# A change to a kernel

A Trainium2 kernel in raw Bass. Each change is traced through the code before it is run; then its result is given, and at the end why.

## The inputs

From the reference program:

~~~python
D_MODEL = 2048
BATCH = 1
SEQ = 256
DEPTH = 1
DEC_BATCH = 8
DEC_SEQ = 8
PAST_LEN = 2048
PAGE_SIZE = 128
E_A = D_MODEL // 2
HA = 4
DA = E_A // HA
CHUNK = 128
HB = 4
E_B = D_MODEL // 2
DV = E_B // HB
DK = DV // 2
K_B = HB * DK
GATE_RANK = 16
GATE_TAU = 16.0
GLA_CHUNK = 16
PLE_DIM = 256
EPS = 1e-6
SPLIT_SIZES = (E_A, E_A, E_A, K_B, K_B, E_B, E_B, GATE_RANK, D_MODEL, D_MODEL)
N_IN = sum(SPLIT_SIZES)
kernel_name = "hybrid_gmlp_gla_gated_merge_step"
_drawn_inputs = setup_inputs
def setup_inputs(seed: int = 0) -> dict:
    key = jax.random.key(seed)
    ks = jax.random.split(key, 20)
    f32 = jnp.float32
    nrm = lambda k, shape, scale: jax.random.normal(k, shape, f32) * scale
    return {
        "x_prompt": nrm(ks[0], (BATCH, SEQ, D_MODEL), 1.0),
        "x_sample": nrm(ks[1], (DEC_BATCH, DEC_SEQ, D_MODEL), 1.0),
        "p_prompt": nrm(ks[2], (DEPTH, BATCH, SEQ, PLE_DIM), 1.0),
        "p_sample": nrm(ks[3], (DEPTH, DEC_BATCH, DEC_SEQ, PLE_DIM), 1.0),
        "state_gla": nrm(ks[4], (DEPTH, DEC_BATCH, HB, DK, DV), 0.5),
        "g_pre": 1.0 + nrm(ks[5], (DEPTH, D_MODEL), 0.05),
        "w_in": nrm(ks[6], (DEPTH, D_MODEL, N_IN), D_MODEL ** -0.5),
        "g_v": 1.0 + nrm(ks[7], (DEPTH, E_A), 0.05),
        "w_s": nrm(ks[8], (DEPTH, HA, CHUNK, CHUNK), CHUNK ** -0.5),
        "b_s": 1.0 + nrm(ks[9], (DEPTH, HA, CHUNK), 0.1),
        "w_a2": nrm(ks[10], (DEPTH, GATE_RANK, K_B), GATE_RANK ** -0.5),
        "b_a": nrm(ks[11], (DEPTH, K_B), 0.1),
        "g_o": 1.0 + nrm(ks[12], (DEPTH, HB, DV), 0.05),
        "w_pa": nrm(ks[13], (DEPTH, E_A, D_MODEL), E_A ** -0.5),
        "w_pb": nrm(ks[14], (DEPTH, E_B, D_MODEL), E_B ** -0.5),
        "w_o": nrm(ks[15], (DEPTH, D_MODEL, D_MODEL), D_MODEL ** -0.5),
        "g_post": 1.0 + nrm(ks[16], (DEPTH, D_MODEL), 0.05),
        "w_pg": nrm(ks[17], (DEPTH, D_MODEL, D_MODEL), D_MODEL ** -0.5),
        "w_pe": nrm(ks[18], (DEPTH, PLE_DIM, D_MODEL), PLE_DIM ** -0.5),
    }
def setup_inputs(seed=0):
    import zlib
    import numpy as np
    out = dict(_drawn_inputs(seed))
    spreads = {}
    factors = {}
    for name, (base, spread) in spreads.items():
        noise = np.random.default_rng([zlib.crc32(name.encode()), seed]).standard_normal(out[name].shape)
        drawn = base * np.exp(spread * noise) if base else spread * noise
        out[name] = __import__('jax').numpy.asarray(drawn.astype(out[name].dtype))
    for name, factor in factors.items():
        out[name] = (out[name] * factor).astype(out[name].dtype)
    return out
~~~

## The kernel

This version passes the check below. Parts that the changes do not touch are left out, as marked.

~~~python
from contextlib import ExitStack, contextmanager
import concourse.bass as bass
import numpy as np
from concourse import mybir
F32, F32R, I32 = mybir.dt.float32, mybir.dt.float32r, mybir.dt.int32
ACT = mybir.ActivationFunctionType
ALU = mybir.AluOpType
P = 128
D = 2048
SEQ, CHUNK = 256, 128
DEC_B, DEC_L = 8, 8
DEC = DEC_B * DEC_L
T = SEQ + DEC
EA = EB = D // 2
HA, HB = 4, 4
DV, DK = EB // HB, EB // HB // 2
RANK, TAU, EPS = 16, 16.0, 1e-6
PLE = 256
KX = D // P
KE = EA // P
UK = 8
BLK = 32
NBLK = SEQ // BLK
MID = BLK // 2 - 1
GRP = 4
S_K = 0
S_Q = S_K + HB
S_V = S_Q + HB
S_ZB = S_V + KE
S_VA = S_ZB + KE
S_ZA = S_VA + KE
S_U = S_ZA + KE
S_GATE = S_U + KE
S_WO = S_GATE + 3 * KX
S_PE = S_WO + KX
S_PG = S_PE + 2
STEPS = S_PG + KX
UNITS = 2 * STEPS
C_GPRE, C_GV, C_GO, C_BA, C_GPOST, C_PARAMS = 0, KX, KX + KE, KX + 2 * KE, KX + 2 * KE + HB, 2 * KX + 2 * KE + HB
C_ID, C_ONE, C_ATT, C_ATS, C_RESET, C_CONSTS = 0, P, 2 * P, 3 * P, 3 * P + DEC, 3 * P + DEC + T
class Tally:
    def __init__(self, sem, value=0):
        self.sem, self.base, self.k = sem, value, 0
    @property
    def value(self):
        return self.base + self.k
    def up(self, ins):
        ins.then_inc(self.sem, 1)
        self.k += 1
    def next(self, eng, n=1):
        self.k += n
        eng.wait_ge(self.sem, self.value)
@contextmanager
def repeat(eng, n, per):
    starts = {t: t.value for t in per}
    with eng.Fori(0, n) as i:
        for t, by in per.items():
            t.base, t.k = starts[t] + by * i, 0
        yield i
        for t, by in per.items():
            assert t.k == by, (t.sem, t.k, by)
    for t, by in per.items():
        t.base, t.k = starts[t] + by * n, 0
def build(nc, A, O):
    ctx = ExitStack()
    with ctx:
        XC = 8
        XB = KX // XC
        def sem(name):
            return ctx.enter_context(nc.semaphore(name))
        KB = 1024
        start = -(-nc.sbuf_base // 64) * 64
        SMALL = 19 * KB + 256
        total = 188 * KB + SMALL
        ctx.enter_context(nc.sbuf_tensor("arena", [P, (total + start - nc.sbuf_base + 3) // 4 + 1], F32))
        def at(name, off, shape, dtype=F32):
            assert off + int(np.prod(shape[1:])) * 4 <= total, name
            return nc.alloc_sbuf_tensor_at(name, shape, dtype, offset=start + off)
        W0, XG0, M0, Y0, X0, C0 = 0, 48 * KB, 88 * KB, 128 * KB, 168 * KB, 188 * KB
        TB = T * 4
# ... lines 81 to 101 left out
        wa2 = at("w_a2_sb", M0 + 7 * slot, [2 * RANK, HB * DK])
# ... lines 103 to 113 left out
        r_o = at("r_o", M0 + 6 * slot, [P, HB, T])
        mhi = at("m_hi", M0, [P, KX, T], F32R)
        mlo = at("m_lo", M0 + 20 * KB, [P, KX, T], F32R)
        vx_t = at("v_stacked_rows", Y0, [P, 2, EB], F32R)
        kx_t = at("k_stacked_rows", Y0 + 8 * KB, [P, 2, HB * DK], F32R)
        v_ts = at("v_tokens_dec", Y0 + 12 * KB, [DEC, EB])
        att_s = at("att_dec", Y0 + 16 * KB, [DEC, HB, DEC])
        st = at("state", Y0 + 17 * KB, [P, HB, DV])
        v_t = at("v_tokens", Y0 + 21 * KB, [P, 2, EB])
        kd_t = at("kd_tokens", Y0 + 29 * KB, [P, 2, HB * DK])
        att0 = at("att0", Y0 + 33 * KB, [P, HB, SEQ])
        att1 = at("att1", Y0 + 37 * KB, [P, HB, P])
        wr_raw = at("w_alr_raw", Y0 + 25 * KB, [P, KX, RANK])
        wr = at("w_alr_parts", Y0 + 26 * KB, [P, KX, 2 * RANK], F32R)
        s0 = at("state_dec", Y0 + 24 * KB, [P, 4, HB, DV])
        o_sq = at("o_sq", Y0, [P, HB, 2, T])
# ... lines 130 to 139 left out
        off = C0
        small = {}
        for name, shape in (("params", [P, C_PARAMS]), ("consts", [P, C_CONSTS]), ("w_s_t", [P, HA, CHUNK]),
                            ("w_s_dec", [DEC, HA, DEC]), ("b_s_sb", [P, HA, CHUNK]), ("decays", [P, HB, 2 * NBLK + 8]),
                            ("r_tok", [P, T]), ("tmp", [P, 4, T]), ("sig", [P, 2, T]), ("warm", [P, 8])):
            small[name] = at(name, off, shape)
            off += -(-int(np.prod(shape[1:])) * 4 // 32) * 32
        par, con, wst, wsb, bs = (small[n] for n in ("params", "consts", "w_s_t", "w_s_dec", "b_s_sb"))
        decays, r_tok, tmp, sig = (small[n] for n in ("decays", "r_tok", "tmp", "sig"))
        ident, ones = con[:, C_ID:C_ID + P], con[:, C_ONE:C_ONE + P]
        def col(c, i):
            return par[:, c + i:c + i + 1]
        bank = [ctx.enter_context(nc.psum_tensor(f"bank{b}", [P, 512], F32)) for b in range(8)]
        VT_BANKS = ((6, 7), (2, 3), (6, 7))
        OP_BANKS = ((6, 7), (2, 3))
        PE_BANKS = ((4, 5, 6, 7), (0, 1, 2, 3), (4, 5, 6, 7), (0, 1, 2, 3))
        VAT_BANKS = ((2, 3), (6, 7), (2, 3))
        O_NORM = tuple(S_ZA + 5 + 2 * h for h in range(HB))
        D64, D128, DDEC = NBLK, NBLK + 4, NBLK + 5
        PG_BANKS = (6, 7)
        NORM_BANK = 3
        H_WITH = (0, 3, 6, 10, KX)
        x_loaded = [sem(f"x_loaded{c}") for c in range(XC)]
        par_loaded, consts_loaded, alrw_loaded = sem("par_loaded"), sem("consts_loaded"), sem("alrw_loaded")
        raw_loaded = [sem(f"raw_loaded{q}") for q in range(4)]
        hi_ready = sem("hi_ready")
        lo_ready = sem("lo_ready")
        units_used = sem("units_used")
        acc_read = sem("acc_read")
        alr_hi, alr_lo = sem("alr_hi"), sem("alr_lo")
        x_rounded, x_split = sem("x_rounded"), sem("x_split")
        alr_done, alr_ready = sem("alr_done"), sem("alr_ready")
        squared = sem("squared")
        sq_ready = sem("sq_ready")
        o_squared = sem("o_squared")
        sum_done = sem("sum_done")
        var_ready = sem("var_ready")
        r_ready = sem("r_ready")
        logits_done = sem("logits_done")
        absneg_ready, softplus_ready = sem("absneg_ready"), sem("softplus_ready")
        spans_ready, exps_ready = sem("spans_ready"), sem("exps_ready")
        decays_kept, gla_in = sem("decays_kept"), sem("gla_in")
        att_zeroed, att_done, att_masked = sem("att_zeroed"), sem("att_done"), sem("att_masked")
        att_copied = sem("att_copied")
        kdt_done, kdt_copied = sem("kdt_done"), sem("kdt_copied")
        vt_done, vt_copied = sem("vt_done"), sem("vt_copied")
        x_hi_parts, x_lo_parts = sem("stacked_rounded"), sem("stacked_split")
        xt_done, xt_copied = sem("stacked_transposed"), sem("stacked_copied")
        ps_done, ps_copied = sem("prompt_state_done"), sem("prompt_state_copied")
        op_done, op_copied = sem("o_prompt_done"), sem("o_prompt_copied")
        kv_done, st_ready = sem("kv_done"), sem("st_ready")
# ... lines 191 to 197 left out
        sig_done = sem("sig_done")
# ... lines 199 to 202 left out
        m_full, m_rounded, m_split = sem("m_full"), sem("m_rounded"), sem("m_split")
        p_loaded, p_rounded, p_split = sem("p_loaded"), sem("p_rounded"), sem("p_split")
        xr_loaded = [sem(f"xr_loaded{c}") for c in range(4)]
        pe_read = sem("pe_read")
        sum_last, hn_ready, h_full, h_rounded, h_split = sem("sum_last"), sem("hn_ready"), sem("h_full"), sem("h_rounded"), sem("h_split")
        out_ready, out_stored = sem("out_ready"), sem("out_stored")
        dve_own, act_own, pool_own = sem("dve_own"), sem("act_own"), sem("pool_own")
        block = ctx.enter_context(nc.Block())
        @block.sync
        def _(sp):
            def load_x(c):
                sp.dma_start(x_sb[:, XB * c:XB * c + XB, :], A["x_t"][:, XB * c:XB * c + XB, :])\
                  .then_inc(x_loaded[c], 16)
            def load_unit(q):
                sp.dma_start(raw[:, q], A["w_units"][q]).then_inc(raw_loaded[q], 16)
            for half in range(2):
                for c in range(XC // 2):
                    load_x(XC // 2 * half + c)
                load_unit(2 * half)
                load_unit(2 * half + 1)
            with sp.Fori(1, UNITS // 4) as i:
                for q in range(4):
                    sp.wait_ge(lo_ready, 4 * i + (q - 3))
                    sp.dma_start(raw[:, q], A["w_units"][4 * i + q]).then_inc(raw_loaded[q], 16)
        @block.scalar
        def _(act):
            sig_t, m_full_t, out_t = Tally(sig_done), Tally(m_full), Tally(out_ready)
            def copy_o_prompt(n):
                act.wait_ge(op_done, n + 1)
                for c in range(2):
                    i = 4 * n + 2 * c
                    act.activation(o_sb[:, i:i + 2, 0:SEQ],
                                   bank[OP_BANKS[n][c]][:, :].rearrange("p (i t) -> p i t", i=2), ACT.Copy)\
                       .then_inc(op_copied, 1)
            def split_hi(s, i=None):
                for half in range(2):
                    q = 2 * (s % 2) + half
                    turn = 16 * ((s + 2) // 2 + 1)
                    used = 2 * (s + 2) + half - 3
                    act.wait_ge(raw_loaded[q], turn if i is None else 16 * i + turn)
                    act.wait_ge(units_used, used if i is None else 4 * i + used)
                    act.activation(whi[:, q], raw[:, q], ACT.Copy).then_inc(hi_ready, 1)
            act.dma_start(par[:, :], A["params"]).then_inc(par_loaded, 16)
            act.dma_start(wr_raw[:], A["w_alr"]).then_inc(alrw_loaded, 16)
            act.wait_ge(par_loaded, 16)
            for k in range(KX):
                if k == XB:
                    act.wait_ge(alrw_loaded, 16)
                    act.activation(wr[:, :, 0:RANK], wr_raw[:], ACT.Copy).then_inc(alr_hi, 1)
                if k % XB == 0:
                    act.wait_ge(x_loaded[k // XB], 16)
                act.activation(xhi[:, k, :], x_sb[:, k, :], ACT.Copy, scale=col(C_GPRE, k)).then_inc(x_rounded, 1)
                if k % 8 == 7:
                    for q in (k // 8 * 2, k // 8 * 2 + 1):
                        act.wait_ge(raw_loaded[q], 16)
                        act.activation(whi[:, q], raw[:, q], ACT.Copy).then_inc(hi_ready, 1)
                    if k == 7:
                        for dst, name in ((con, "consts"), (wst, "w_s_t"), (wsb, "w_s_dec"), (bs, "b_s_rows")):
                            act.dma_start(dst[:], A[name]).then_inc(consts_loaded, 16)
                        for n in range(2):
                            act.dma_start(wa2[RANK * n:RANK * n + RANK, :], A["w_a2"]).then_inc(consts_loaded, 16)
            def root(n, out, x):
                act.wait_ge(var_ready, n)
                act.activation(out, x, ACT.Sqrt).then_inc(r_ready, 1)
            for s in range(S_K, S_V):
                split_hi(s)
                if s == S_K:
                    act.activation(squares[:, 8:16, :], x_sb[:, 8:16, :], ACT.Square).then_inc(squared, 1)
                if s == S_K + 1:
                    root(1, r_tok[:, :], tmp[:, 0, :])
                if s == S_Q:
                    act.wait_ge(absneg_ready, 1)
                    act.activation(cum[:], cum[:], ACT.Exp).then_inc(act_own, 1)
                    act.wait_ge(act_own, 1)
                    act.activation(cum[:], cum[:], ACT.Ln, bias=1.0).then_inc(softplus_ready, 1)
            act.wait_ge(spans_ready, 4)
            act.activation(q_dec[:], cum[:], ACT.Exp, scale=1 / TAU).then_inc(exps_ready, 1)
            act.activation(k_mid[:], q_mid[:], ACT.Exp, scale=-1 / TAU).then_inc(exps_ready, 1)
            act.wait_ge(exps_ready, 2)
            act.activation(q_mid[:], q_mid[:], ACT.Exp, scale=1 / TAU).then_inc(exps_ready, 1)
            act.activation(k_dec[:], k_dec[:], ACT.Exp, scale=1 / TAU).then_inc(exps_ready, 1)
            with repeat(act, KE // 2, {}) as i:
                for b in range(2):
                    split_hi(S_V + b, i)
            def sigmoid(s):
                act.wait_ge(acc_read, s + 1)
                sig_t.up(act.activation(sig[:, s % 2, :], tmp[:, s % 2, :], ACT.Sigmoid))
            def copy_banks(dst, banks, rows, done):
                for c, b in enumerate(banks):
                    act.activation(dst[:, 512 * c:512 * c + 512], bank[b][0:rows, :], ACT.Copy).then_inc(done, 1)
            for t, s in enumerate(range(S_ZB, S_VA)):
                split_hi(s)
                sigmoid(s)
                if t == 0:
                    act.wait_ge(att_done, 1)
                    act.wait_ge(att_masked, 3)
                    for sub in range(2):
                        r0, r1 = 2 * BLK * sub, 2 * BLK * sub + BLK
                        part = bank[6][:, :].rearrange("p (c h t) -> p c h t", c=2, h=HB)
                        for c, dst in enumerate((att0, att1)):
                            act.activation(dst[r0:r1, :, r1:r1 + BLK], part[r0:r1, c, :, BLK * sub:BLK * sub + BLK],
                                           ACT.Copy).then_inc(att_copied, 1)
                    part = bank[7][:, :].rearrange("p (c h t) -> p c h t", c=2, h=HB)
                    for c, dst in enumerate((att0, att1)):
                        act.activation(dst[0:64, :, 64:P], part[0:64, c, :, :], ACT.Copy).then_inc(att_copied, 1)
                    act.activation(att0[:, :, P:SEQ], bank[2][:, :].rearrange("p (h t) -> p h t", h=HB), ACT.Copy)\
                       .then_inc(att_copied, 1)
                if t == 1:
                    v_new = v_sb[:, :, SEQ:T].rearrange("p i (b t) -> p i b t", t=DEC_L)
                    k_new = k_dec[:, :, SEQ:T].rearrange("p i (b t) -> p i b t", t=DEC_L)
                    for n in (0, 2):
                        act.activation(v_x[:, :, :, n, :].bitcast(F32R), v_new, ACT.Copy).then_inc(x_hi_parts, 1)
                    for n in (0, 1):
                        act.activation(k_x[:, :, :, n, :].bitcast(F32R), k_new, ACT.Copy).then_inc(x_hi_parts, 1)
                    act.wait_ge(kdt_done, 1)
                    copy_banks(kd_t[:].rearrange("p c n -> p (c n)"), (4, 5), P, kdt_copied)
# ... lines 319 to 334 left out
            def root_o(h):
                root(3 + h, r_o[:, h, :], r_o[:, h, :])
            def load_s0(b):
                act.dma_start(s0[:, b % 4], A["s0"][b].rearrange("h d v -> d h v")).then_inc(s0_loaded[b % 4], 16)
            def finish(b):
                act.wait_ge(st_ready, HB * (b + 1))
                act.dma_start(O["st_dec"][b].rearrange("h d v -> d h v"), s0[:, b % 4]).then_inc(s0_stored[b % 4], 16)
# ... lines 342 to 352 left out
            for b, s in enumerate(range(S_ZA, S_U)):
# ... lines 354 to 357 left out
                if b == 0:
                    finish(6)
                    act.wait_ge(o_done, DEC_B)
                    act.activation(o_sb[:, :, SEQ:T], bank[6][:, :].rearrange("p (i t) -> p i t", t=DEC),
                                   ACT.Copy).then_inc(o_copied, 1)
                if b == 1:
                    finish(7)
# ... lines 365 to 378 left out
            for j, s in enumerate(range(S_U, S_GATE)):
                split_hi(s)
                act.wait_ge(y_full, j + 1)
                act.activation(yhi[0][:, j, :], tmp[:, 2 + j % 2, :], ACT.Copy).then_inc(y_rounded, 1)
                act.wait_ge(yb_full, j + 1)
                act.activation(yhi[1][:, j, :], o_sb[:, j, :], ACT.Copy, scale=col(C_GO, j)).then_inc(y_rounded, 1)
                if s in O_NORM:
                    root_o(O_NORM.index(s))
            with repeat(act, KX // 2, {sig_t: 4, m_full_t: 2}) as i:
                for b in range(2):
                    for g in range(3):
                        n = 3 * b + g
                        for half in range(2):
# ... lines 392 to 395 left out
                            act.wait_ge(units_used, 12 * i + used)
                            act.activation(whi[:, q], raw[:, q], ACT.Copy).then_inc(hi_ready, 1)
                        if g < 2:
                            act.wait_ge(acc_read, 6 * i + (S_GATE + n + 1))
                            sig_t.up(act.activation(sig[:, g, :], tmp[:, g, :], ACT.Sigmoid))
                        else:
                            m_full_t.next(act)
                            act.activation(mhi[:, 2 * i + b, :], tmp[:, 2, :], ACT.Copy).then_inc(m_rounded, 1)
            act.wait_ge(units_used, 2 * S_WO)
            act.dma_start(p_raw[:], A["p_t"]).then_inc(p_loaded, 16)
            for c in range(4):
                act.dma_start(h_sb[:, 4 * c:4 * c + 4, :], A["x_t"][:, 4 * c:4 * c + 4, :]).then_inc(xr_loaded[c], 16)
            for b in range(2):
                split_hi(S_WO + b)
            act.wait_ge(p_loaded, 16)
            act.activation(p_hi[:], p_raw[:], ACT.Copy).then_inc(p_rounded, 1)
            with repeat(act, KX // 2 - 1, {}) as i:
                for b in range(2):
                    split_hi(S_WO + 2 + b, i)
            act.activation(small["warm"][0:1, 0:1], par[0:1, 0:1], ACT.Sqrt, scale=0.0).then_inc(act_own, 1)
            root(3 + HB, r_tok[:, :], r_tok[:, :])
            for n in range(4):
                act.wait_ge(units_used, 2 * S_PE + n + 1)
                for c in range(4):
                    act.activation(pe_out[:, 4 * n + c, :], bank[PE_BANKS[n][c]][:, 0:T], ACT.Copy).then_inc(pe_read, 1)
                act.wait_ge(raw_loaded[n], 16 * (S_PG // 2 + 1))
                act.activation(whi[:, n], raw[:, n], ACT.Copy).then_inc(hi_ready, 1)
                for k in range(H_WITH[n], H_WITH[n + 1]):
                    act.wait_ge(h_full, k + 1)
                    act.activation(mhi[:, k, :], h_sb[:, k, :], ACT.Copy).then_inc(h_rounded, 1)
            def last_gate(s, b, i=None, used=None, at_=None):
                used = used or 2 * s + 2
                act.wait_ge(units_used, used if i is None else 4 * i + used)
                sig_t.up(act.activation(sig[:, b, :], bank[at_ or b][:, 0:T], ACT.Sigmoid))
            def store(j):
                out_t.next(act)
                act.dma_start(O["y"][:, j, :], pe_out[:, j, :]).then_inc(out_stored, 16)
            for j in range(2):
                split_hi(S_PG + j)
                last_gate(S_PG + j, j, used=2 * S_PG + 3 + j, at_=PG_BANKS[j])
            with repeat(act, KX // 2 - 2, {sig_t: 2, out_t: 2}) as i:
                for b in range(2):
                    split_hi(S_PG + 2 + b, i)
                    last_gate(S_PG + 2 + b, b, i)
                    store(2 * i + b)
            for j in range(KX - 2, KX):
                last_gate(S_PG + j, j % 2)
                store(j - 2)
            store(KX - 2)
            store(KX - 1)
            act.wait_ge(out_stored, 16 * KX)
            act.wait_ge(cv_stored, 16)
        @block.vector
        def _(dve):
            own = Tally(dve_own)
            acc_t = Tally(acc_read)
            sig_t = Tally(sig_done, 2 * KE)
            m_full_t, m_round_t = Tally(m_full), Tally(m_rounded)
            out_t = Tally(out_ready)
            st_t = Tally(st_ready)
            def then(ins):
                own.up(ins)
                dve.wait_ge(dve_own, own.value)
            def low(q, ready, used):
                dve.wait_ge(hi_ready, ready)
                dve.wait_ge(units_used, used)
                dve.tensor_tensor(wlo[:, q], raw[:, q], whi[:, q].bitcast(F32), ALU.subtract).then_inc(lo_ready, 1)
            def split_lo(s, i=None):
                for half in range(2):
                    u = 2 * (s + 2) + half
                    low(2 * (s % 2) + half, *((u + 1, u - 3) if i is None else (4 * i + (u + 1), 4 * i + (u - 3))))
            def sums(s, i=None, by=4):
                dve.wait_ge(units_used, 2 * s + 2 if i is None else by * i + (2 * s + 2))
            def variance(out, src, n):
                then(dve.tensor_scalar(out, src, 1.0 / n, EPS, ALU.mult, ALU.add))
                dve.reciprocal(out, out).then_inc(var_ready, 1)
            dve.wait_ge(par_loaded, 16)
            for k in range(KX):
                if k == XB:
                    dve.wait_ge(alr_hi, 1)
                    dve.tensor_tensor(wr[:, :, RANK:2 * RANK], wr_raw[:], wr[:, :, 0:RANK].bitcast(F32),
                                      ALU.subtract).then_inc(alr_lo, 1)
                dve.wait_ge(x_rounded, k + 1)
                dve.scalar_tensor_tensor(xlo[:, k, :], x_sb[:, k, :], col(C_GPRE, k), xhi[:, k, :].bitcast(F32),
                                         ALU.mult, ALU.subtract).then_inc(x_split, 1)
                if k % 8 == 7:
                    for q in (k // 8 * 2, k // 8 * 2 + 1):
                        dve.wait_ge(hi_ready, q + 1)
                        dve.tensor_tensor(wlo[:, q], raw[:, q], whi[:, q].bitcast(F32), ALU.subtract)\
                           .then_inc(lo_ready, 1)
            dve.wait_ge(consts_loaded, 16 * 6)
            r = r_tok[:, :]
            for s in range(S_K, S_V):
# ... lines 489 to 545 left out
            def gate_input(s, n):
                sums(s)
                if n >= 2:
                    dve.wait_ge(gate_ready, n - 1)
                acc_t.up(dve.tensor_tensor(tmp[:, s % 2, :], bank[s % 2][:, 0:T], r, ALU.mult))
            for t, s in enumerate(range(S_ZB, S_VA)):
                split_lo(s)
                gate_input(s, t)
                if t == 0:
                    dve.wait_ge(att_zeroed, 3)
                    dve.wait_ge(att_done, 1)
                    mask = con[:, C_ATT:C_ATT + P].bitcast(I32)
# ... lines 558 to 575 left out
            def variance_o(h):
                dve.wait_ge(sum_done, 3)
                variance(r_o[:, h, :], bank[4 + h][:, 0:T], DV)
            def new_state(b):
                dve.wait_ge(kv_done, b + 1)
                dve.wait_ge(o_done, b + 1)
                for h in range(HB):
                    kv = bank[4 + h // 2][:, DV * (h % 2):DV * (h % 2) + DV]
                    st_t.up(dve.scalar_tensor_tensor(s0[:, b % 4, h, :], s0[:, b % 4, h, :],
                                                     decays[:, h, DDEC + b:DDEC + b + 1], kv, ALU.mult, ALU.add))
# ... lines 586 to 591 left out
            for b, s in enumerate(range(S_ZA, S_U)):
# ... lines 593 to 606 left out
                if b >= 4:
# ... lines 608 to 610 left out
                    for c in range(2):
                        i = 2 * (b - 4) + c
                        h = i // 2
                        dve.tensor_tensor(sp_sb[:, i, 0:SEQ].rearrange("p (c t) -> p c t", t=CHUNK),
                                          bank[2 + c][:, 0:SEQ].rearrange("p (c t) -> p c t", t=CHUNK),
                                          bs[:, h:h + 1, :].to_broadcast([P, 2, CHUNK]), ALU.add).then_inc(sp_read, 1)
                        dve.tensor_tensor(sp_sb[:, i, SEQ:T].rearrange("p (c t) -> p c t", t=DEC_L),
                                          bank[2 + c][:, SEQ:T].rearrange("p (c t) -> p c t", t=DEC_L),
                                          bs[:, h:h + 1, 0:DEC_L].to_broadcast([P, DEC_B, DEC_L]), ALU.add)\
                           .then_inc(sp_read, 1)
            def y_low(j):
                dve.wait_ge(y_rounded, 2 * j + 1)
                dve.tensor_tensor(ylo[0][:, j, :], tmp[:, 2 + j % 2, :], yhi[0][:, j, :].bitcast(F32), ALU.subtract)\
                   .then_inc(y_split, 1)
                dve.wait_ge(y_rounded, 2 * j + 2)
                dve.scalar_tensor_tensor(ylo[1][:, j, :], o_sb[:, j, :], col(C_GO, j), yhi[1][:, j, :].bitcast(F32),
                                         ALU.mult, ALU.subtract).then_inc(y_split, 1)
            dve.wait_ge(gate_ready, 2 * KE)
            for j, s in enumerate(range(S_U, S_GATE)):
# ... lines 630 to 637 left out
                if j >= 2:
                    dve.wait_ge(y_split, 2 * j - 2)
                dve.wait_ge(acc_read, acc_t.value)
                dve.tensor_tensor(tmp[:, 2 + j % 2, :], tmp[:, j % 2, :], za_gate[:, j, :], ALU.mult).then_inc(y_full, 1)
                if j:
# ... lines 643 to 645 left out
            dve.wait_ge(y_split, 2 * KE)
            with repeat(dve, KX // 2, {acc_t: 6, sig_t: 4, own: 2, m_full_t: 2, m_round_t: 2}) as i:
                for b in range(2):
                    for g in range(3):
# ... lines 650 to 658 left out
                    acc_t.up(dve.tensor_tensor(tmp[:, 3, :], bank[3][:, 0:T], sig[:, 1, :], ALU.mult))
                    dve.wait_ge(acc_read, acc_t.value)
                    m_full_t.up(dve.tensor_tensor(tmp[:, 2, :], tmp[:, 2, :], tmp[:, 3, :], ALU.add))
                    m_round_t.next(dve)
                    dve.tensor_tensor(mlo[:, 2 * i + b, :], tmp[:, 2, :], mhi[:, 2 * i + b, :].bitcast(F32),
                                      ALU.subtract).then_inc(m_split, 1)
                    dve.wait_ge(m_split, 2 * i + (b + 1))
            def wo_sums(s, i=None, j=None):
                u = 2 * (s + 2)
                q = 2 * (s % 2)
                low(q, *((u + 1, u - 3) if i is None else (4 * i + (u + 1), 4 * i + (u - 3))))
                sums(s, i)
                acc_t.up(dve.tensor_copy(mo_sb[:, j, :], bank[s % 2][:, 0:T]))
                if s != S_WO + KX - 1:
                    low(q + 1, *((u + 2, u - 2) if i is None else (4 * i + (u + 2), 4 * i + (u - 2))))
            for b in range(2):
                wo_sums(S_WO + b, None, b)
            dve.wait_ge(p_rounded, 1)
            dve.tensor_tensor(p_lo[:], p_raw[:], p_hi[:].bitcast(F32), ALU.subtract).then_inc(p_split, 1)
            with repeat(dve, KX // 2 - 2, {acc_t: 2}) as i:
                for b in range(2):
                    wo_sums(S_WO + 2 + b, i, 2 * i + (2 + b))
            for b in range(2):
                wo_sums(S_WO + KX - 2 + b, None, KX - 2 + b)
            dve.wait_ge(acc_read, acc_t.value)
            dve.tensor_tensor(tmp[:, 0, :], mo_sb[:, KX - 1, :], mo_sb[:, KX - 1, :], ALU.mult).then_inc(sum_last, 1)
            low(3, 2 * S_PE + 4, 2 * S_PE)
            dve.wait_ge(sum_done, 4)
            variance(r_tok[:, :], bank[NORM_BANK][:, 0:T], D)
            AHEAD = 4
            def h_norm(k):
                dve.scalar_tensor_tensor(mo_sb[:, k, :], mo_sb[:, k, :], col(C_GPOST, k), r, ALU.mult, ALU.mult)\
                   .then_inc(hn_ready, 1)
            for n in range(4):
                if n == 0:
                    dve.wait_ge(r_ready, 3 + HB)
                    dve.wait_ge(sum_last, 1)
                    for k in range(AHEAD):
                        h_norm(k)
                low(n, 2 * S_PG + n + 1, 2 * S_PE + n + 1)
                for k in range(H_WITH[n], H_WITH[n + 1]):
                    if k + AHEAD < KX:
                        h_norm(k + AHEAD)
                    dve.wait_ge(h_rounded, k + 1)
                    dve.tensor_tensor(mlo[:, k, :], h_sb[:, k, :], mhi[:, k, :].bitcast(F32), ALU.subtract)\
                       .then_inc(h_split, 1)
            def output(j, b):
                sig_t.next(dve)
                acc_t.up(dve.tensor_tensor(tmp[:, b, :], sig[:, b, :], pe_out[:, j, :], ALU.mult))
                dve.wait_ge(acc_read, acc_t.value)
                out_t.up(dve.tensor_tensor(pe_out[:, j, :], tmp[:, b, :], h_sb[:, j, :], ALU.add))
                dve.wait_ge(out_ready, out_t.value)
            for j in range(2):
                split_lo(S_PG + j)
                output(j, j)
            with repeat(dve, KX // 2 - 2, {sig_t: 2, acc_t: 2, out_t: 2}) as i:
                for b in range(2):
                    split_lo(S_PG + 2 + b, i)
                    output(2 * i + (b + 2), b)
            for j in range(KX - 2, KX):
                output(j, j % 2)
        @block.gpsimd
        def _(pool):
            own = Tally(pool_own)
            def then(ins):
                own.up(ins)
                pool.wait_ge(pool_own, own.value)
            for x in (att0, att1, att_s):
                pool.memset(x[:], 0.0).then_inc(att_zeroed, 1)
            for c in range(2):
                if c == 0:
                    for n in range(XC // 2):
                        pool.wait_ge(x_loaded[n], 16)
                    then(pool.tensor_tensor(squares[:, 0:8, :], x_sb[:, 0:8, :], x_sb[:, 0:8, :], ALU.mult))
                else:
                    pool.wait_ge(squared, 1)
                for w in (4, 2):
                    a = 8 * c
                    then(pool.tensor_tensor(squares[:, a:a + w, :], squares[:, a:a + w, :],
                                            squares[:, a + w:a + 2 * w, :], ALU.add))
            pool.tensor_tensor(squares[:, 0:2, :], squares[:, 0:2, :], squares[:, 8:10, :], ALU.add).then_inc(sq_ready, 1)
            pool.wait_ge(consts_loaded, 16 * 6)
            for w, n in ((wst, CHUNK), (wsb, DEC)):
                pool.affine_select(out=w[:], in_=w[:], compare_op=ALU.is_ge, fill=0.0, base=0,
                                   pattern=[[0, HA], [1, n]], channel_multiplier=-1).then_inc(ws_masked, 1)
            pool.wait_ge(acc_read, S_V)
            pool.wait_ge(decays_kept, 2)
            for x, y in ((k_dec, k_sb), (q_dec, q_sb), (k_mid, k_sb), (q_mid, q_sb)):
                pool.tensor_tensor(x[:], x[:], y[:], ALU.mult).then_inc(gla_in, 1)
            blk_k = k_dec[:, :, 0:SEQ].rearrange("p h (c t) -> p h c t", t=BLK)
            blk_q = q_dec[:, :, 0:SEQ].rearrange("p h (c t) -> p h c t", t=BLK)
            def decayed(out, x, d0, d1=None, step=1, positions=BLK):
                if d0 is None:
                    return pool.tensor_copy(out, x)
                n = 1 if d1 is None else len(range(d0, d1, step))
                by = decays[:, :, d0:(d0 + 1 if d1 is None else d1):step]
                if n == 1:
                    return pool.tensor_tensor(out, x, by.to_broadcast([P, HB, positions]), ALU.mult)
                by = by.rearrange("p h (c o) -> p h c o", o=1).to_broadcast([P, HB, n, positions])
                return pool.tensor_tensor(out, x, by, ALU.mult)
# ... lines 759 to 773 left out
            def add_squares(x, first, last):
                if first:
                    then(pool.tensor_tensor(v_sum[:, :], x, x, ALU.mult))
                else:
                    then(pool.tensor_tensor(v_sq[:, :], x, x, ALU.mult))
                    add = pool.tensor_tensor(v_sum[:, :], v_sum[:, :], v_sq[:, :], ALU.add)
                    if last:
                        add.then_inc(sq_ready, 1)
                    else:
                        then(add)
            def gate(n, out):
                pool.wait_ge(sig_done, n + 1)
                pool.tensor_tensor(out, tmp[:, n % 2, :], sig[:, n % 2, :], ALU.mult).then_inc(gate_ready, 1)
            for t in range(KE):
                gate(t, zb_gate[:, t, :])
            for c in range(KE):
                pool.wait_ge(acc_read, S_VA + c + 1)
                add_squares(va_sb[:, c, :], c == 0, c == KE - 1)
            for b in range(KE):
# ... lines 793 to 808 left out
            for j in range(KE):
                pool.wait_ge(r_ready, 3 + j // 2)
                then(pool.tensor_tensor(o_sb[:, j, :], o_sb[:, j, :], r_o[:, j // 2, :], ALU.mult))
                pool.tensor_tensor(o_sb[:, j, :], o_sb[:, j, :], zb_gate[:, j, :], ALU.mult).then_inc(yb_full, 1)
            pool.wait_ge(acc_read, S_WO + 1)
            then(pool.tensor_tensor(sig[:, 0, :], mo_sb[:, 0, :], mo_sb[:, 0, :], ALU.mult))
            with repeat(pool, KX - 3, {own: 2}) as i:
                pool.wait_ge(acc_read, i + (S_WO + 2))
                then(pool.tensor_tensor(sig[:, 1, :], mo_sb[:, i + 1, :], mo_sb[:, i + 1, :], ALU.mult))
                then(pool.tensor_tensor(sig[:, 0, :], sig[:, 0, :], sig[:, 1, :], ALU.add))
            pool.wait_ge(acc_read, S_WO + KX - 1)
            then(pool.tensor_tensor(sig[:, 1, :], mo_sb[:, KX - 2, :], mo_sb[:, KX - 2, :], ALU.mult))
            pool.tensor_tensor(sig[:, 0, :], sig[:, 0, :], sig[:, 1, :], ALU.add).then_inc(sq_ready, 1)
# ... lines 822 to 827 left out
        def _(pe):
            def product(acc, q, hi, lo, k0, first, last, used=True, wait_k=None):
                for k in range(UK):
                    if wait_k is not None:
                        pe.wait_ge(wait_k, k0 + k + 1)
                    h, l = whi[:, q, k, :], wlo[:, q, k, :]
                    pe.matmul(acc, h, hi[:, k0 + k, :], start=first and k == 0, stop=False)
                    pe.matmul(acc, h, lo[:, k0 + k, :], start=False, stop=False)
                    m = pe.matmul(acc, l, hi[:, k0 + k, :], start=False, stop=last and k == UK - 1)
                m.then_inc(units_used, 1)
            def ready(u, i=None, by=4):
                pe.wait_ge(lo_ready, u + 1 if i is None else by * i + (u + 1))
            def step(s, hi, lo, i=None, by=2, free=None, wait_k=None, acc=None):
                if free is not False:
                    n = s - 1 if free is None else free
                    pe.wait_ge(acc_read, n if i is None else by * i + n)
                acc = acc or bank[s % 2]
                for half in range(2):
                    ready(2 * s + half, i, 2 * by)
                    product(acc[:, 0:T], 2 * (s % 2) + half, hi, lo, UK * half, half == 0, half == 1,
                            wait_k=wait_k)
            def sum_partitions(acc, x):
                return pe.matmul(acc, ones, x, start=True, stop=True)
            def three(acc, h, l, hi, lo, first, last):
                pe.matmul(acc, h, hi, start=first, stop=False)
                pe.matmul(acc, h, lo, start=False, stop=False)
                return pe.matmul(acc, l, hi, start=False, stop=last)
            pe.wait_ge(alr_lo, 1)
            for half in range(2):
# ... lines 857 to 862 left out
                for b in range(2):
                    ready(2 * half + b)
                    product(bank[b][:, 0:T], 2 * half + b, xhi, xlo, UK * half, half == 0, half == 1)
            pe.wait_ge(consts_loaded, 16 * 6)
            for s in range(S_K + 2, S_V):
                if s == S_K + 2:
                    step(s, xhi, xlo, acc=bank[2], free=False)
                    pe.wait_ge(sq_ready, 1)
                    pe.matmul(bank[5][:, 0:T], ones, squares[:, 0, :], start=True, stop=False)
                    pe.matmul(bank[5][:, 0:T], ones, squares[:, 1, :], start=False, stop=True).then_inc(sum_done, 1)
                elif s == S_K + 3:
                    step(s, xhi, xlo, acc=bank[3], free=False)
# ... lines 875 to 883 left out
            def to_tokens(x, t, banks, done):
                w = P if t < 2 else DEC
                for i in range(KE):
                    m = pe.transpose(bank[banks[i // 4]][0:w, P * (i % 4):P * (i % 4) + P],
                                     x[:, i, P * t:P * t + w], ident)
                m.then_inc(done, 1)
            def stack_rows(x, n, banks):
                for g in range(2):
                    for i in range(n):
                        c = n * g + i
                        m = pe.transpose(bank[banks[c // 4]][:, P * (c % 4):P * (c % 4) + P],
                                         x[:, i, GRP * g:GRP * g + GRP].rearrange("p b n t -> p (b n t)"), ident)
                m.then_inc(xt_done, 1)
            def o_prompt(n):
                for c in range(4):
                    i = 4 * n + c
                    acc = bank[OP_BANKS[n][c // 2]][:, SEQ * (c % 2):SEQ * (c % 2) + SEQ]
                    v0, v1 = (v_t[:, t, P * i:P * i + P] for t in range(2))
                    pe.matmul(acc[:, 0:P], v0, att0[:, i // 2, 0:P], start=True, stop=True)
                    pe.matmul(acc[:, P:SEQ], v0, att0[:, i // 2, P:SEQ], start=True, stop=False)
                    m = pe.matmul(acc[:, P:SEQ], v1, att1[:, i // 2, :], start=False, stop=True)
                m.then_inc(op_done, 1)
# ... lines 906 to 984 left out
            for b, s in enumerate(range(S_ZA, S_U)):
# ... lines 986 to 1006 left out
                if b >= 4:
# ... lines 1008 to 1012 left out
                    for c in range(2):
                        i = 2 * (b - 4) + c
                        for t in range(2):
                            pe.matmul(bank[2 + c][:, P * t:P * t + P], va_t[:, t, P * i:P * i + P],
                                      wst[:, i // 2, :], start=True, stop=True)
                        m = pe.matmul(bank[2 + c][:, SEQ:T], va_ts[:, P * i:P * i + P], wsb[:, i // 2, :],
                                      start=True, stop=True)
                    m.then_inc(sp_done, 1)
            for j, s in enumerate(range(S_U, S_GATE)):
                step(s, xhi, xlo)
            with repeat(pe, KX // 2, {}) as i:
                for b in range(2):
                    for g in range(2):
                        step(S_GATE + 3 * b + g, xhi, xlo, i, 6)
                    s = S_GATE + 3 * b + 2
                    pe.wait_ge(y_split, 2 * KE)
                    pe.wait_ge(acc_read, 6 * i + (s - 1))
                    for half in range(2):
                        ready(2 * s + half, i, 12)
                        product(bank[2 + half][:, 0:T], 2 * (s % 2) + half, yhi[half], ylo[half], 0, True, True)
            step(S_WO, mhi, mlo, wait_k=m_split)
            step(S_WO + 1, mhi, mlo)
            with repeat(pe, KX // 2 - 1, {}) as i:
                for b in range(2):
                    step(S_WO + 2 + b, mhi, mlo, i)
            pe.wait_ge(p_split, 1)
            for n in range(4):
                if n == 1:
                    pe.wait_ge(acc_read, S_PE)
                if n >= 2:
                    pe.wait_ge(pe_read, 4 * (n - 1))
                ready(2 * S_PE + n)
                for c in range(4):
                    if n == 0 and c == 2:
                        pe.wait_ge(sq_ready, 3)
                        pe.matmul(bank[NORM_BANK][:, 0:T], ones, sig[:, 0, :], start=True, stop=False)
                        pe.wait_ge(sum_last, 1)
                        pe.matmul(bank[NORM_BANK][:, 0:T], ones, tmp[:, 0, :], start=False, stop=True)\
                          .then_inc(sum_done, 1)
                    if n == 1 and PE_BANKS[n][c] == NORM_BANK:
                        pe.wait_ge(var_ready, 3 + HB)
                    for k in range(PLE // P):
                        m = three(bank[PE_BANKS[n][c]][:, 0:T], whi[:, n, 2 * c + k, :], wlo[:, n, 2 * c + k, :],
                                  p_hi[:, k, :], p_lo[:, k, :], k == 0, k == PLE // P - 1)
                m.then_inc(units_used, 1)
            pe.wait_ge(pe_read, 12)
            for half in range(2):
                ready(2 * S_PG + 2 * half + 1)
                for k in range(UK):
                    n = UK * half + k
                    pe.wait_ge(h_split, n + 1)
                    for b in range(2):
                        m = three(bank[PG_BANKS[b]][:, 0:T], whi[:, 2 * half + b, k, :], wlo[:, 2 * half + b, k, :],
                                  mhi[:, n, :], mlo[:, n, :], n == 0, n == KX - 1)
                        if k == UK - 1:
                            m.then_inc(units_used, 1)
            pe.wait_ge(pe_read, 16)
            with repeat(pe, KX // 2 - 1, {}) as i:
                for b in range(2):
                    step(S_PG + 2 + b, mhi, mlo, i, free=S_PE + 1 + b)
def columns():
    sizes = (EA, EA, EA, HB * DK, HB * DK, EB, EB, RANK, D, D)
    u, va, za, q, k, vb, zb, lr, ma, mb = np.cumsum((0,) + sizes[:-1]).tolist()
    order = [s + P * i for s, n in ((k, HB), (q, HB), (vb, KE), (zb, KE), (va, KE), (za, KE), (u, KE)) for i in range(n)]
    return order, lr, ma, mb
def constants():
    c = np.zeros((P, C_CONSTS), np.float32)
    c[:, C_ID:C_ID + P] = np.eye(P)
    c[:, C_ONE:C_ONE + P] = 1
    s, t = np.mgrid[0:P, 0:P]
    c[:, C_ATT:C_ATT + P] = (s // BLK == t // BLK) & (t >= s)
    s, t = np.mgrid[0:DEC, 0:DEC]
    c[:DEC, C_ATS:C_ATS + DEC] = (s // DEC_L == t // DEC_L) & (t >= s)
    c[:, C_RESET:C_RESET + T] = 1
    c[:, C_RESET:C_RESET + SEQ:BLK] = 0
    c[:, C_RESET + SEQ:C_RESET + T:DEC_L] = 0
    return c
def kernel(**inputs):
    import concourse.bacc as _bacc
    from concourse.bass_utils import run_bass_kernel_spmd as _run
    a = {n: np.asarray(v) for n, v in inputs.items()}
    f32 = np.float32
    def tokens_last(prompt, sample):
        x = np.concatenate([prompt.reshape(SEQ, -1), sample.reshape(DEC, -1)])
        return np.ascontiguousarray(x.reshape(T, -1, P).transpose(2, 1, 0))
# ... lines 1098 to 1101 left out
    def add(w, c):
        for k in range(0, w.shape[0], UK * P):
            units[at[0]] = w[k:k + UK * P, c:c + P].reshape(UK, P, P).transpose(1, 0, 2)
            at[0] += 1
# ... lines 1106 to 1119 left out
    assert at[0] == UNITS
    for s in (S_K, S_PG):
        units[2 * s + 1:2 * s + 3] = units[[2 * s + 2, 2 * s + 1]]
    params = np.concatenate([a[n][0].reshape(-1, P).T for n in ("g_pre", "g_v", "g_o", "b_a", "g_post")], axis=1)
    w_s = a["w_s"][0]
    w_s_dec = np.zeros((DEC, HA, DEC), f32)
# ... lines 1126 to 1143 left out
    A = {n: nc.dram_tensor(f"in_{n}", v.shape, F32, kind="ExternalInput").ap() for n, v in arrays.items()}
    O = {n: nc.dram_tensor(f"out_{n}", s, F32, kind="ExternalOutput").ap() for n, s in outs.items()}
# ... lines 1146 to 1156 left out
~~~

## The check

Each version is built for the chip and then run in the instruction-level simulator with its race detector on. The run must end, and the outputs must be finite and agree with the reference within bounds. A version can fail by a data race, a semaphore race, a deadlock, NaN or inf, wrong values, a read of memory that it has not written, or a refusal by the build. The simulator fills memory that was never written with NaN and refuses most reads of bytes that still belong to an earlier tile.

## Change 1, to the kernel above

~~~diff
--- before.py
+++ after.py
@@ -158,7 +158,7 @@
         D64, D128, DDEC = NBLK, NBLK + 4, NBLK + 5
         PG_BANKS = (6, 7)
         NORM_BANK = 3
-        H_WITH = (0, 3, 6, 10, KX)
+        H_WITH = (0, 2, 5, 9, KX)
         x_loaded = [sem(f"x_loaded{c}") for c in range(XC)]
         par_loaded, consts_loaded, alrw_loaded = sem("par_loaded"), sem("consts_loaded"), sem("alrw_loaded")
         raw_loaded = [sem(f"raw_loaded{q}") for q in range(4)]
@@ -169,6 +169,7 @@
         alr_hi, alr_lo = sem("alr_hi"), sem("alr_lo")
         x_rounded, x_split = sem("x_rounded"), sem("x_split")
         alr_done, alr_ready = sem("alr_done"), sem("alr_ready")
+        tables_loaded = sem("tables_loaded")
         squared = sem("squared")
         sq_ready = sem("sq_ready")
         o_squared = sem("o_squared")
@@ -218,8 +219,15 @@
             for half in range(2):
                 for c in range(XC // 2):
                     load_x(XC // 2 * half + c)
+                    if half == 0 and c == 0:
+                        sp.dma_start(par[:, :], A["params"]).then_inc(par_loaded, 16)
+                        sp.dma_start(wr_raw[:], A["w_alr"]).then_inc(alrw_loaded, 16)
                 load_unit(2 * half)
                 load_unit(2 * half + 1)
+            for dst, name in ((con, "consts"), (wst, "w_s_t"), (wsb, "w_s_dec"), (bs, "b_s_rows")):
+                sp.dma_start(dst[:], A[name]).then_inc(consts_loaded, 16)
+            for n in range(2):
+                sp.dma_start(wa2[RANK * n:RANK * n + RANK, :], A["w_a2"]).then_inc(consts_loaded, 16)
             with sp.Fori(1, UNITS // 4) as i:
                 for q in range(4):
                     sp.wait_ge(lo_ready, 4 * i + (q - 3))
@@ -242,8 +250,8 @@
                     act.wait_ge(raw_loaded[q], turn if i is None else 16 * i + turn)
                     act.wait_ge(units_used, used if i is None else 4 * i + used)
                     act.activation(whi[:, q], raw[:, q], ACT.Copy).then_inc(hi_ready, 1)
-            act.dma_start(par[:, :], A["params"]).then_inc(par_loaded, 16)
-            act.dma_start(wr_raw[:], A["w_alr"]).then_inc(alrw_loaded, 16)
+            act.wait_ge(att_zeroed, 1)
+            act.activation(small["warm"][0:1, 1:2], att1[0:1, 0, 0:1], ACT.Copy).then_inc(tables_loaded, 1)
             act.wait_ge(par_loaded, 16)
             for k in range(KX):
                 if k == XB:
@@ -256,11 +264,6 @@
                     for q in (k // 8 * 2, k // 8 * 2 + 1):
                         act.wait_ge(raw_loaded[q], 16)
                         act.activation(whi[:, q], raw[:, q], ACT.Copy).then_inc(hi_ready, 1)
-                    if k == 7:
-                        for dst, name in ((con, "consts"), (wst, "w_s_t"), (wsb, "w_s_dec"), (bs, "b_s_rows")):
-                            act.dma_start(dst[:], A[name]).then_inc(consts_loaded, 16)
-                        for n in range(2):
-                            act.dma_start(wa2[RANK * n:RANK * n + RANK, :], A["w_a2"]).then_inc(consts_loaded, 16)
             def root(n, out, x):
                 act.wait_ge(var_ready, n)
                 act.activation(out, x, ACT.Sqrt).then_inc(r_ready, 1)
@@ -412,7 +415,8 @@
             with repeat(act, KX // 2 - 1, {}) as i:
                 for b in range(2):
                     split_hi(S_WO + 2 + b, i)
-            act.activation(small["warm"][0:1, 0:1], par[0:1, 0:1], ACT.Sqrt, scale=0.0).then_inc(act_own, 1)
+            act.activation(small["warm"][0:1, 0:1], par[0:1, 0:1], ACT.Sqrt, scale=0.0)\
+               .then_inc(tables_loaded, 1)
             root(3 + HB, r_tok[:, :], r_tok[:, :])
             for n in range(4):
                 act.wait_ge(units_used, 2 * S_PE + n + 1)
@@ -685,7 +689,7 @@
             low(3, 2 * S_PE + 4, 2 * S_PE)
             dve.wait_ge(sum_done, 4)
             variance(r_tok[:, :], bank[NORM_BANK][:, 0:T], D)
-            AHEAD = 4
+            AHEAD = 5
             def h_norm(k):
                 dve.scalar_tensor_tensor(mo_sb[:, k, :], mo_sb[:, k, :], col(C_GPOST, k), r, ALU.mult, ALU.mult)\
                    .then_inc(hn_ready, 1)
@@ -723,7 +727,7 @@
             def then(ins):
                 own.up(ins)
                 pool.wait_ge(pool_own, own.value)
-            for x in (att0, att1, att_s):
+            for x in (att1, att0, att_s):
                 pool.memset(x[:], 0.0).then_inc(att_zeroed, 1)
             for c in range(2):
                 if c == 0:
@@ -1067,9 +1071,11 @@
                         if k == UK - 1:
                             m.then_inc(units_used, 1)
             pe.wait_ge(pe_read, 16)
-            with repeat(pe, KX // 2 - 1, {}) as i:
-                for b in range(2):
-                    step(S_PG + 2 + b, mhi, mlo, i, free=S_PE + 1 + b)
+            for b in range(2):
+                step(S_PG + 2 + b, mhi, mlo, free=False)
+            with repeat(pe, KX // 2 - 2, {}) as i:
+                for b in range(2):
+                    step(S_PG + 4 + b, mhi, mlo, i, free=S_PE + 3 + b)
 def columns():
     sizes = (EA, EA, EA, HB * DK, HB * DK, EB, EB, RANK, D, D)
     u, va, za, q, k, vb, zb, lr, ma, mb = np.cumsum((0,) + sizes[:-1]).tolist()
~~~

### Trace

1. Hunks in order.
   - `H_WITH` becomes (0, 2, 5, 9, 16): how many h tiles each of the four PE steps carries, on ACT and DVE.
   - New semaphore `tables_loaded`.
   - The loads of `par`, `wr_raw`, `con`, `wst`, `wsb`, `bs` and `wa2` move from ACT to SP.
   - ACT gains a Copy from `att1` to `small["warm"][0:1, 1:2]` after `att_zeroed` 1.
   - The ACT constant DMAs at k == 7 go.
   - The warm Sqrt increments `tables_loaded` in place of `act_own`.
   - `AHEAD` goes from 4 to 5.
   - Pool memset order becomes att1, att0, att_s.
   - The PE tail peels two steps with `free=False`; the loop starts at S_PG + 4 with free S_PE + 3 + b. It touches banks 0 and 1, `acc_read` and, indirectly, whatever that wait ordered.

2. Constants: S_V = 8, S_ZB = 16, S_VA = 24, S_ZA = 32, S_U = 40, S_GATE = 48, S_WO = 96, S_PE = 112, S_PG = 114, STEPS = 130, UNITS = 260.

3. `H_WITH` and `AHEAD`: does every k still get normed once? DVE does k = 0..4 at n = 0. Then `if k + AHEAD < KX: h_norm(k + AHEAD)` for k = 0..10 gives 5..15, so sixteen in order. The bounds cover 0..1, 2..4, 5..8 and 9..15 on both engines. At n = 0, ACT does `hi_ready` 229, then waits for `h_full` 1 and 2; DVE has normed five tiles before `low(0, 229, 225)`, so tile 1 does not wait on DVE work that itself waits on ACT. Each `h_rounded` wait has its ACT copy earlier in the same n. The Pool lines that raise `h_full` are left out. No cycle shows.

4. SP loads: `par_loaded` still gets one +16, `alrw_loaded` one, and `consts_loaded` six, so `16 * 6` is exact. SP has no wait before these DMAs, so they start. The destinations were previously written with only x loads and the first two units awaited; `con`, `wst`, `wsb` and `bs` live in the small area of their own. `wa2` sits at M0 + 7*slot; the neighbouring layout is left out. Consumers wait for the full counts as before.

5. ACT warm read: `act.wait_ge(att_zeroed, 1)` precedes the read of `att1[0:1, 0, 0:1]`. Which memset meets 1? The reordered loop memsets att1 first, and the Trainium skill's GPSIMD reference says an instruction completes only when all eight cores are done; each core takes its instructions in order, so the second memset cannot complete before the first. The value read is 0.0. The one-element SBUF Copy is legal, and warm[0:1, 1:2] has no other printed user. Later att1 writers wait on much later events reached through ACT's own increments.

6. `act_own`: the only printed wait is `act.wait_ge(act_own, 1)` before Ln, met by the Exp. Removing the later increment affects no printed wait.

7. PE tail, bank reuse. Step 116 uses bank 0 and step 117 bank 1. Their last content is PE_BANKS[3] = (0, 1, 2, 3), which ACT copies into `pe_out` with `pe_read`. `pe.wait_ge(pe_read, 16)` stands just ahead of the peeled steps, so the banks themselves are free. Steps 114 and 115 are in banks 6 and 7.

8. Tail counts. `acc_read` is 112 after the wo sums, and output(j) lifts it to 113 + j. New step 118 waits 115, that is output(2), whose sigmoid read bank 0. Step 119 waits 116. Last trip i = 5: steps 128 and 129 wait 125 and 126, output(12) and output(13). Same as before for those steps. Steps 116 and 117 used to wait 113 and 114, output(0) and output(1); these waits are gone.

9. What else did those waits order? Question: `sig[:, 0, :]` is written by ACT for step 114, read by DVE in output(0), and written again by ACT for step 116. ACT runs `last_gate(S_PG + 2 + b, b, i)`, whose only wait is `units_used` >= 2*116 + 2 = 234. Formerly step 116 on PE waited for `acc_read` 113, incremented by `tensor_tensor(tmp[:, 0], sig[:, 0], pe_out[:, 0])`, so the chain was DVE read, PE, ACT write. With `free=False` that link is absent.

10. Is there another chain from output(0) to that sigmoid? Step 116 on PE waits `lo_ready` 233 and 234. DVE produces those in `split_lo(S_PG)`, u = 232 and 233, which stands before `output(0, 0)`. So they do not follow the read.

11. ACT's own waits up to that point. `split_hi(115)`: units 234 and 235, `units_used` 231 and 232. `last_gate(115)`: `units_used` 2*115 + 4 = 2*114 + 4 = 232. `split_hi(116)`: units 236 and 237, `units_used` 233 and 234. Raw units 236 and 237 are loaded after SP waits `lo_ready` 4*59 - 3 = 233 and 234, again from split_lo(114). Units 234 and 235 need 231 and 232. None comes after output(0).

12. Does `store(0)` help? It waits `out_ready` 1, which does follow the read, but in the loop body it is issued after `last_gate(116, 0)`. It orders only later sigmoids. The pre-loop j = 0, 1 part has no store.

13. Same for slot 1: `last_gate(117, 1)` waits `units_used` 236, and step 117 needs `lo_ready` 235 and 236 from `split_lo(115)`, ahead of `output(1, 1)`. store(0) before it gives only output(0). So the write of sig[:, 1] is also unordered with output(1)'s read.

14. Middle trip: step 118 waits `acc_read` 115, after output(2)'s read of sig[:, 0], and ACT's sigmoid 118 follows it. The loop is ordered; only the two peeled steps lose the link.

15. Size of the exposure: in time, output(0) probably reads long before step 116 ends, as PE has 48 matmuls to stream, so the values may well be right. Still the read and the overwrite are on two engines with no semaphore path. The big-picture page of the Trainium skill says that engines run in parallel and synchronize only through semaphores, with unsynced access a real hazard.

16. Weighing: the loads, counts, norm order and PSUM banks close. The removed `acc_read` waits leave a write-after-read on `sig[:, 0, :]`, then on `sig[:, 1, :]`, that nothing orders, on every schedule. No wait is unmet, so no hang is expected. The forecast is a data race on `sig`, met first at the sigmoid of step 116 against output(0).

Verdict before the run: it fails with a data race (chance of passing: 8 in 100).

### Result

The version failed with a data race.

~~~text
RaceCondition: Single-core race (core 0)
WRITE(sig_117) without proper synchronization with prior op READ(sig_117) which is DVE instruction #575, but this WRITE is only synchronized with DVE instructions through #574.
Prior Instruction I-1960 : DVE TensorTensor wait:S[sig_done]>=49 out=[dt.float32@tmp_116_set:[[1280, 128], [1, 320]]] in=[dt.float32@sig_117_set:[[640, 128], [1, 320]], dt.float32@pe_out_57_set:[[5120, 128], [1, 320]]] op=AluOpType.mult  update:S[acc_read]++1
Current Instruction I-947 : ACT Activation wait:S[units_used]>=R[Activation_tmp_942] out=[dt.float32@sig_117_set:[[640, 128], [1, 320]]] in=[dt.float32@bank0_set:[[512, 128], [1, 320]], 0, 1, 0] func=ActivationFunctionType.Sigmoid  update:S[sig_done]++1
~~~

## Trying a fix

Steps 9 to 13 found it. DVE #575, waiting `sig_done` 49, is `output(0, 0)`; I-947 is the sigmoid of step 116 on `bank0`, waiting only `units_used`. ACT must wait `acc_read` 113, then 114 for slot 1, itself; PE can then keep `free=False`.

~~~diff
--- before.py
+++ after.py
@@ -441,4 +441,5 @@
                 for b in range(2):
                     split_hi(S_PG + 2 + b, i)
+                    act.wait_ge(acc_read, 2 * i + (S_PE + 1 + b))
                     last_gate(S_PG + 2 + b, b, i)
                     store(2 * i + b)
~~~

Each looped sigmoid now follows `output(2 * i + b)`, the last reader of its `sig` slot. That output needs only earlier sigmoids and split halves that ACT issued before the new wait, so no cycle forms. `acc_read` rises by two a trip, matching `2 * i`, and only DVE raises it. The last two gates stay ordered through PE's `free` waits. The remaining risk is another fault later in the tail, which looks small. Chance of passing: 90 in 100.

The patched version passed the check.

The pass confirms that ACT's waits order both peeled overwrites in the simulator; the patched version was not run on a chip. This cures the fault and keeps the peeled steps. From i = 1 the wait repeats an order that PE already gives. "ACT must wait" is too strong: restoring PE's two waits would order it too. "needs only earlier sigmoids and split halves" omits `low`'s wait for `units_used`, which PE raises without needing the gated sigmoid.

## Why change 1 failed

The deciding rule, from the Trainium skill's big-picture page, is that engines synchronize only through semaphores and unsynced access is a real hazard. Before the change, PE's `free=S_PE + 1 + b` passed the order of DVE's reads on to ACT through `units_used`. A chip has the same gap, but step 116 streams 48 matmuls first, so whether values would go wrong is unclear; not run.

The trace in hindsight. The forecast was right, and by the reported pair. Steps 9 to 11 decided it: the removed wait, then no other chain from output(0). Step 11 is false in "2*115 + 4 = 2*114 + 4 = 232": 2*115 + 4 is 234, and the code gives 2*114 + 3 + 1 = 232, so its conclusion stands. Step 4 is false in "only x loads and the first two units awaited": ACT had also waited `par_loaded` and `alrw_loaded`. Step 3 is false in "does not wait on DVE work that itself waits on ACT": the first five norms wait for `r_ready` 7, which ACT raises in `root(3 + HB, r_tok[:, :], r_tok[:, :])`; that call stands ahead of ACT's `h_full` waits, so still no cycle follows. Steps 3, 4, 5 and 6 rested partly on left-out lines. Step 13's second race, on `sig[:, 1, :]`, is ordered in the patched version by `acc_read` 114. The pass settles in the simulator the open doubts about moved loads, `AHEAD` and `H_WITH`.

To carry over. When a wait is removed from a PE step because its PSUM bank is free, check which SBUF slots that wait also protected through the chain. Here, in the failing version, ACT's sigmoid overwrites `sig`, and only PE's wait on `acc_read` had ordered that write after the DVE read.
